# A change to a kernel

A Trainium2 kernel in Tile for eight cores. Each change is traced through the code before it is run; then its result is given, and at the end why.

## The inputs

From the reference program:

~~~python
D_MODEL = 1024
BATCH = 1
SEQ = 1024
DEPTH = 1
N_META = 16
BLOCK = 128
PAD_FRONT = BLOCK - N_META
WINDOW = 128
A_HEADS = 4
A_QK_DIM = 64
A_V_DIM = 2 * A_QK_DIM
A_WIDTH = A_HEADS * A_V_DIM
B_HEADS = 8
B_KV_HEADS = 2
B_GROUP = B_HEADS // B_KV_HEADS
B_HEAD_DIM = 64
B_WIDTH = B_HEADS * B_HEAD_DIM
B_KV_WIDTH = B_KV_HEADS * B_HEAD_DIM
N_BUCKETS = 32
MAX_DISTANCE = 128
N_BIAS_HEADS = A_HEADS + B_HEADS
EPS = 1e-6
NEG = -1e30
COLS = [A_HEADS * 2 * A_QK_DIM, A_HEADS * 2 * A_QK_DIM, A_WIDTH, A_WIDTH,
        B_WIDTH, B_KV_WIDTH, B_KV_WIDTH, B_WIDTH, D_MODEL, D_MODEL]
SPLITS = [int(v) for v in np.cumsum(COLS)[:-1]]
D_IN = int(sum(COLS))
kernel_name = "hybrid_diffattn_swa_gated_encoder"
_drawn_inputs = setup_float32
def setup_float32(seed: int = 0) -> dict:
    key = jax.random.key(0)
    ks = jax.random.split(key, 20)
    f32 = jnp.float32
    nrm = lambda k, shape, s: jax.random.normal(k, shape, f32) * s
    return {
        "x": nrm(ks[0], (BATCH, SEQ, D_MODEL), 1.0),
        "meta_tokens": nrm(ks[1], (N_META, D_MODEL), 1.0),
        "rel_bias": nrm(ks[2], (N_BUCKETS, N_BIAS_HEADS), 0.5),
        "pre_norm_g": 1.0 + nrm(ks[3], (DEPTH, D_MODEL), 0.01),
        "w_in": nrm(ks[4], (DEPTH, D_MODEL, D_IN), D_MODEL ** -0.5),
        "b_in": nrm(ks[5], (DEPTH, D_IN), 0.01),
        "lambda_q1": nrm(ks[6], (DEPTH, A_QK_DIM), 0.1),
        "lambda_k1": nrm(ks[7], (DEPTH, A_QK_DIM), 0.1),
        "lambda_q2": nrm(ks[8], (DEPTH, A_QK_DIM), 0.1),
        "lambda_k2": nrm(ks[9], (DEPTH, A_QK_DIM), 0.1),
        "subln_g": 1.0 + nrm(ks[10], (DEPTH, A_V_DIM), 0.01),
        "sink": nrm(ks[11], (DEPTH, B_HEADS), 0.5),
        "w_out_a": nrm(ks[12], (DEPTH, A_WIDTH, D_MODEL), A_WIDTH ** -0.5),
        "w_out_b": nrm(ks[13], (DEPTH, B_WIDTH, D_MODEL), B_WIDTH ** -0.5),
        "w_out": nrm(ks[14], (DEPTH, D_MODEL, D_MODEL), D_MODEL ** -0.5),
        "post_norm_g": 1.0 + nrm(ks[15], (DEPTH, D_MODEL), 0.01),
    }
def setup_float32(seed=0):
    import zlib
    import numpy as np
    out = dict(_drawn_inputs(seed))
    spreads = {}
    factors = {'pre_norm_g': 3.955,
     'lambda_q1': 2.953,
     'lambda_k2': 8.0,
     'subln_g': 42.779,
     'sink': 64.0,
     'post_norm_g': 46.146,
     'b_in': 4.591}
    for name, (base, spread) in spreads.items():
        noise = np.random.default_rng([zlib.crc32(name.encode()), seed]).standard_normal(out[name].shape)
        drawn = base * np.exp(spread * noise) if base else spread * noise
        out[name] = __import__('jax').numpy.asarray(drawn.astype(out[name].dtype))
    for name, factor in factors.items():
        out[name] = (out[name] * factor).astype(out[name].dtype)
    return out
def setup_inputs():
    return {k: jnp.asarray(v).astype(jnp.bfloat16) for k, v in setup_float32(0).items()}
~~~

## The kernel

This version passes the check below. Parts that the changes do not touch are left out, as marked.

~~~python
import numpy as np
import ml_dtypes
import concourse.bass as bass
import concourse.tile as tile
from concourse import mybir
from concourse.libnrt import get_dma_mask_from_physical, logical_to_physical_core_id, PhysicalAddress
from concourse.kernels.custom_comms.operand import DstId, remote_transfer
AF = mybir.ActivationFunctionType
OP = mybir.AluOpType
BF = mybir.dt.bfloat16
F32 = mybir.dt.float32
EPS = 1e-6
BIG = 1e30
M0 = 1040
MA = 2064
def input_shard_spec():
    return {"x": (None, ("core_b", "hbm"), None)}
def _bucket(rel):
    n = np.abs(rel)
    edges = np.array([12, 16, 23, 32, 46, 64, 91])
# ... lines 21 to 37 stand in the diff
    w_in = ins["w_in"][0]
    b_in = ins["b_in"]
    out = outs[0][0]
# ... lines 41 to 48 stand in the diff
    msk = np.zeros((4, 2, 128), np.float32)
    msk[0, 0, :112] = BIG
    msk[3, 1, :] = BIG
# ... lines 52 to 58 stand in the diff
        tc.sbuf_pool(name="per", bufs=1) as per,
        tc.sbuf_pool(name="wk", bufs=2) as wk,
        tc.psum_pool(name="ps", bufs=2) as psS,
        tc.psum_pool(name="pm", bufs=4) as psM,
        tc.manual_schedule(),
    ):
        def P(name, shape, dt=BF, tag=None):
            return per.tile(shape, dt, name=name, tag=tag or name)
        def big(shape, dt):
            t_ = wk.tile([128, 2080], F32, name="big", tag="big")
            n = int(np.prod(shape[1:]))
            v = t_[0:shape[0], 0:n] if dt == F32 else t_[0:shape[0], :].bitcast(dt)[:, 0:n]
            if len(shape) == 3:
                v = v.rearrange("p (a b) -> p a b", a=shape[1])
            return v
        def pm(shape, dt=F32):
            return psM.tile(shape, dt, name="m", tag="m")
        def psum2():
            return psS.tile([128, 2, 512], F32, name="s", tag="s")
        kall = P("kall", [128, 4, 2, 256])
        vall = P("vall", [128, 4, 2, 256])
# ... lines 80 to 121 stand in the diff
        wv3 = w_in.rearrange("(k p) c -> p k c", p=128)
        gated = []
        def gate(*tiles):
            for g_ in tiles:
                V.memset(g_[0:1, 0, 0:1], 0.0)
        def wtile(name, n):
            return P(name, [128, 8, n])
        def wload(t, segs):
            o = 0
            for off, w in segs:
# ... lines 132 to 140 stand in the diff
        wv = wtile("wv", 320)
        wload(wv, [(s * 256 + 1024, 256), (s * 64 + 2688, 64)])
        wqa = wtile("wqa", 256)
# ... lines 144 to 183 stand in the diff
                else:
# ... lines 185 to 255 stand in the diff
                    lg = arm.logical
                    r = lg % 8
                    psrc = int(arm) % 128
                    items = []
                    for (dr, dst, src, sem, n) in plan(r):
                        pd = logical_to_physical_core_id(lg - r + dr, arm.node_id_4, trn_type="TRN2")
                        items.append((get_dma_mask_from_physical(psrc, pd), pd, dst, src, sem, n))
                    items.sort(key=lambda it: bin(it[0]).count("1"))
                    taken = 0
                    tr = []
                    for (mask, pd, dst, src, sem, n) in items:
                        free = mask & ~taken
                        es = sorted((e for e in range(16) if free >> e & 1),
                                    key=lambda e: (e % 8 >= 4, e))[:n]
                        assert len(es) == n
                        m = sum(1 << e for e in es)
                        taken |= m
                        pa = PhysicalAddress.from_phys(pd)
                        tr.append(remote_transfer(dst_ids=[DstId(rid=pa.rid, pnc=pa.pnc)], dma_engine_mask=m,
                                                  remote_sem=sem.sem, src=src, dst=dst))
                    if tr:
# ... lines 277 to 283 stand in the diff
            EB = P("EB", [128, 2, 4, 384])
            woa, wob = P("woa", [128, 4, 512]), P("wob", [128, 4, 512])
            wo = P("wo", [128, 8, 1024])
            mk = P("mk", [128, 2, 128])
# ... lines 288 to 290 left out
            sy.dma_start(out=mk[:].rearrange("p a c -> p (a c)"), in_=c_msk[bass.ds(j, 1), :].partition_broadcast(128))
            sy.dma_start(out=nsink[:], in_=ins["sink"][:, bass.ds(s * 4, 4)].partition_broadcast(128))
            for i, nm_ in enumerate(["lambda_q1", "lambda_k1", "lambda_q2", "lambda_k2"]):
                sy.dma_start(out=lamv[:, i, :], in_=ins[nm_][:, :].partition_broadcast(128))
            sy.dma_start(out=E[:], in_=bass.AP(scrA, scrA[bass.ds(s * 2, 1), bass.ds(769 - j * 256, 1168)].offset,
                                               [[1, 128], [MA, 2], [1, 1168]]))
            def load_eb():
                for t in range(2):
                    sy.dma_start(out=EB[:, t], in_=bass.AP(scrS, scrS[bass.ds(s * 4, 1), 257:257 + 384].offset,
                                                           [[1, 128], [1024, 4], [1, 384]]))
            def load_woab(t, src):
                v = src.rearrange("(k p) c -> p k c", p=128)
                for i, off in enumerate([s * 2, 2 - s * 2]):
# ... lines 304 to 310 stand in the diff
                sy.dma_start(out=t[:, :, h * 256:(h + 1) * 256], in_=wv3[:, :, bass.ds(off + h * 256, 256)])
            grp = lambda r: [4 * (r // 4) + i for i in range(4)]
            def proj(w, h, n, m0=128):
                ps = pm([128, 512])
                for k in range(8):
                    T.matmul(ps[:, 0:n], lhsT=w[:, k, h * m0:(h + 1) * m0], rhs=hnT[:, k, 0:n], start=(k == 0), stop=(k == 7))
                return ps
            kas = P("kas", [128, 2, 256])
            for h in range(2):
                ps = proj(wka, h, 272)
                c = cols[:, C_KA + h:C_KA + h + 1]
                S.activation(out=kas[:, h, :], in_=ps[:, 0:256], func=AF.Identity, bias=c)
                for m in range(2):
                    V.tensor_scalar(out=kbd[m * 64:(m + 1) * 64, h, m * 16:(m + 1) * 16],
                                    in0=ps[m * 64:(m + 1) * 64, 256:272],
                                    scalar1=c[m * 64:(m + 1) * 64, :], scalar2=None, op0=OP.add)
            send(lambda r: [(d, kall[:, r % 4], kas[:], semK, 4) for d in grp(r)])
            cc.wait_inc(semK, 16, acquire=[kall[:]])
            neglam = P("neglam", [128, 1], F32)
            nsf = P("nsf", [128, 4], F32)
            lp = P("lp", [128, 2, 64], F32)
            ls = P("ls", [128, 2], F32)
            le = P("le", [128, 2], F32)
            V.tensor_tensor(out=lp[:], in0=lamv[:, 0::2, :], in1=lamv[:, 1::2, :], op=OP.mult)
# ... lines 335 to 342 stand in the diff
                c0 = [0, 128, 144][t]
                ps = pm([128, 512])
                for k in range(8):
                    T.matmul(ps[:, 0:320], lhsT=hnT[:, k, c0:c0 + 128], rhs=wv[:, k, :], start=(k == 0), stop=(k == 7))
                V.tensor_tensor(out=vas[:, t, :] if t < 2 else vam[:], in0=ps[:, 0:256], in1=vbias[:, 0:256], op=OP.add)
                V.tensor_tensor(out=kvb[:, t, 128:192], in0=ps[:, 256:320], in1=vbias[:, 256:320], op=OP.add)
            send(lambda r: [(d, vall[:, r % 4], vas[:], semV, 4) for d in grp(r)])
            cc.wait_inc(semV, 16, acquire=[vall[:]])
            V.tensor_tensor(out=neglam[:], in0=le[:, 1:2], in1=le[:, 0:1], op=OP.subtract)
            V.tensor_scalar(out=neglam[:], in0=neglam[:], scalar1=-(0.8 - 0.6), scalar2=None, op0=OP.add)
            qaT = P("qaT", [128, 2, 256])
# ... lines 354 to 367 stand in the diff
            S.activation(out=kvb[:, 2, 112:128], in_=ps[:, 256:272], func=AF.Identity, bias=ckb)
            def nbr(r):
                b, jj = 4 * (r // 4), r % 4
                lo = (b + jj - 1, kvnext[:], kvb[:, 0, :], semB, 8) if jj else (r, kvprev[:], kvb[:, 2, :], semB, 8)
                hi = (b + jj + 1, kvprev[:], kvb[:, 1, :], semB, 8) if jj < 3 else (r, kvnext[:], kvb[:, 0, :], semB, 8)
                return [lo, hi]
            send(nbr)
# ... lines 375 to 381 stand in the diff
                V.tensor_tensor(out=EB[:, 1, :, 256:384], in0=EB[:, 1, :, 256:384],
                                in1=mk[:, 1:2, :].broadcast_to([128, 4, 128]), op=OP.max)
            zs = P("zs", [128, 4, 256])
            def zproj(i):
                w, h, cb = (wza, i, C_ZA + i) if i < 2 else (wzb, i - 2, C_ZB + i - 2)
                ps = proj(w, h, 256)
                th = wk.tile([128, 256], BF, name="th")
# ... lines 389 to 395 stand in the diff
                S.activation(out=thg[:, i, :], in_=ps[:, 0:256], func=AF.Tanh, bias=hcols[:, C_G + i:C_G + i + 1], scale=0.5)
            ogs = [[P(f"ogs{t}{ab}", [128, 2, 128]) for ab in range(2)] for t in range(2)]
            class UnitA:
                def __init__(u, t, h):
                    u.t, u.h, u.sp = t, h, [None, None]
                def mm(u, hf):
                    t, h = u.t, u.h
                    q = qaT[:, h, t * 128:(t + 1) * 128]
                    u.sp[hf] = psum2()
                    for m in range(2):
                        T.matmul(u.sp[hf][:, m, :], lhsT=q[m * 64:m * 64 + 64, :],
                                 rhs=kall[m * 64:m * 64 + 64, 2 * hf:2 * hf + 2, h, :], start=True, stop=True)
                    if hf == 0:
                        u.sm = pm([128, 512])
                        T.matmul(u.sm[:, 0:32], lhsT=q, rhs=kbd[:, h, :], start=True, stop=True)
                        u.ssb = big([128, 2, 1040], F32)
                        u.mn = wk.tile([128, 3, 2], F32, name="mn")
                        u.l = wk.tile([128, 2], F32, name="l")
                def sx(u, hf, ms=(0, 1)):
                    off, h = 128 * (1 - u.t), u.h
                    for m in ms:
                        if hf == 0:
                            V.tensor_tensor_reduce(out=u.ssb[:, m, 0:16], in0=u.sm[:, m * 16:(m + 1) * 16], in1=E[:, h, off:off + 16],
                                                   scale=1.0, scalar=3e38, op0=OP.add, op1=OP.min, accum_out=u.mn[:, 0, m:m + 1])
                        c = 16 + 512 * hf
                        V.tensor_tensor_reduce(out=u.ssb[:, m, c:c + 512], in0=u.sp[hf][:, m, :], in1=E[:, h, off + c:off + c + 512],
                                               scale=1.0, scalar=u.mn[:, hf, m:m + 1], op0=OP.add, op1=OP.min,
                                               accum_out=u.mn[:, hf + 1, m:m + 1])
                        if hf == 1:
                            S.activation(out=Pp[h][:, m, 112:1152], in_=u.ssb[:, m, :], func=AF.Exp, bias=u.mn[:, 2, m:m + 1],
                                         scale=-1.0, accum_out=u.l[:, m:m + 1])
                def d(u):
                    rl = wk.tile([128, 2], F32, name="rl")
                    V.reciprocal(out=rl[:], in_=u.l[:])
                    V.tensor_tensor(out=rl[:, 1:2], in0=rl[:, 1:2], in1=neglam[:], op=OP.mult)
                    u.D = wk.tile([128, 2, 128], BF, name="D")
                    for m in range(2):
                        V.tensor_scalar(out=u.D[:, m, :], in0=J, scalar1=rl[:, m:m + 1], scalar2=None, op0=OP.mult)
                    u.aT = wk.tile([128, 9, 128], BF, name="aT", tag="pT")
                def tr(u, g):
                    pt = pm([128, 3, 128])
                    for b in range(3):
                        blk = 3 * g + b
                        for m in range(2):
                            T.matmul(pt[:, b, :], lhsT=Pp[u.h][:, m, blk * 128:(blk + 1) * 128], rhs=u.D[:, m, :],
                                     start=(m == 0), stop=(m == 1))
                    if g == 2:
                        u.ev = lambda: V.tensor_copy(out=u.aT[:, 3 * g:3 * g + 3, :], in_=pt[:])
                    else:
                        S.copy(out=u.aT[:, 3 * g:3 * g + 3, :], in_=pt[:])
                def o(u):
                    u.op = pm([128, 128])
                    for blk in range(9):
                        v = vam[:, u.h * 128:(u.h + 1) * 128] if blk == 0 else \
                            vall[:, (blk - 1) // 2, (blk - 1) % 2, u.h * 128:(u.h + 1) * 128]
                        T.matmul(u.op[:], lhsT=u.aT[:, blk, :], rhs=v, start=(blk == 0), stop=(blk == 8))
                def sq(u):
                    u.ss = wk.tile([128, 1], F32, name="ssA")
                    junk = wk.tile([128, 128], BF, name="junkA")
                    S.activation(out=junk[:], in_=u.op[:], func=AF.Square, accum_out=u.ss[:])
                def ms(u):
                    ms = wk.tile([128, 1], F32, name="msA")
                    V.tensor_scalar(out=ms[:], in0=u.ss[:], scalar1=1.0 / 128, scalar2=EPS, op0=OP.mult, op1=OP.add)
                    u.rs = wk.tile([128, 1], F32, name="rsA")
# ... lines 460 to 466 stand in the diff
                    T.transpose(pt[:], u.on[:], ID)
                    V.scalar_tensor_tensor(out=ogs[t][0][:, h, :], in0=pt[:], scalar=gsub[:],
                                           in1=zs[:, h, t * 128:(t + 1) * 128], op0=OP.mult, op1=OP.mult)
                    if h == 1:
                        og_send(t, 0)
            class UnitB:
                def __init__(u, t):
                    u.t = t
                def mm(u, pr):
                    t = u.t
                    if pr == 0:
                        u.sp = [None, None]
                        u.ssb = big([128, 4, 385], F32)
                        u.mn = wk.tile([128, 4], F32, name="mnb")
                        u.PB = wk.tile([128, 4, 385], BF, name="PB")
                    kb = [kvprev[:, 0:128], kvb[:, 0, 0:128], kvb[:, 1, 0:128]] if t == 0 else \
                         [kvb[:, 0, 0:128], kvb[:, 1, 0:128], kvnext[:, 0:128]]
                    sp = u.sp[pr] = psum2()
                    for c in ((1, 2, 0) if t == 0 else (0, 1, 2)):
                        for hh in range(2):
                            T.matmul(sp[:, hh, c * 128:(c + 1) * 128],
                                     lhsT=qbT[hh * 64:hh * 64 + 64, pr, t * 128:(t + 1) * 128],
                                     rhs=kb[c][hh * 64:hh * 64 + 64, :], start=True, stop=True)
                def sx(u, pr, ms=(0, 1)):
                    if pr == 0:
                        V.tensor_copy(out=u.ssb[:, :, 384:385], in_=nsf[:].unsqueeze(2))
                        u.pT = wk.tile([128, 4, 3, 128], BF, name="pTb", tag="pT")
                    for hh in ms:
                        h = 2 * pr + hh
                        V.tensor_tensor_reduce(out=u.ssb[:, h, 0:384], in0=u.sp[pr][:, hh, 0:384], in1=EB[:, u.t, h, :], scale=1.0,
                                               scalar=nsf[:, h:h + 1], op0=OP.add, op1=OP.min, accum_out=u.mn[:, h:h + 1])
                        S.activation(out=u.PB[:, h, :], in_=u.ssb[:, h, :], func=AF.Exp, bias=u.mn[:, h:h + 1], scale=-1.0)
                def d(u):
                    pass
                def tr(u, g):
                    if g == 2:
                        return
                    pt = pm([128, 2, 3, 128], BF)
                    for hh in range(2):
                        for b in range(3):
                            T.transpose(pt[:, hh, b, :], u.PB[:, 2 * g + hh, b * 128:(b + 1) * 128], J)
                    if g == 1:
                        u.ev = lambda: V.tensor_copy(out=u.pT[:, 2:4], in_=pt[:])
                    else:
                        S.copy(out=u.pT[:, 0:2], in_=pt[:])
# ... lines 512 to 524 left out
                def ms(u):
                    pass
                def nrm(u):
                    rl = wk.tile([128, 4], F32, name="rlb")
                    V.reciprocal(out=rl[:], in_=u.op[:, :, 64:65].rearrange("p h o -> p (h o)"))
                    u.on = wk.tile([128, 4, 64], BF, name="onb")
                    V.tensor_tensor(out=u.on[:], in0=u.op[:, :, 0:64], in1=rl[:].unsqueeze(2).broadcast_to([128, 4, 64]), op=OP.mult)
                def f2(u):
                    t = u.t
                    pt = pm([128, 2, 128], BF)
                    for pr in range(2):
                        T.transpose(pt[:, pr, :], u.on[:, 2 * pr:2 * pr + 2, :].rearrange("p h d -> p (h d)"), ID)
                    V.tensor_tensor(out=ogs[t][1][:], in0=pt[:], in1=zs[:, 2:4, t * 128:(t + 1) * 128], op=OP.mult)
                    og_send(t, 1)
            def og_send(t, ab):
                send(lambda r: [((r + 4) % 8, ogr[t][ab][:], ogs[t][ab][:], semO[t][ab], 8)])
                cc.wait_inc(semO[t][ab], 8, acquire=[ogr[t][ab][:]])
            mxs = {}
            def yhalf(t, ab):
                w = wob if ab else woa
                ps = pm([128, 4, 128])
                first = True
                for src, ko in ((ogs[t][ab], 0), (ogr[t][ab], 2)):
                    for c in range(4):
                        for k in range(2):
                            T.matmul(ps[:, c, :], lhsT=w[:, ko + k, c * 128:(c + 1) * 128], rhs=src[:, k, :],
                                     start=first, stop=(ko == 2 and k == 1 and c == 3), skip_group_check=True)
                            first = False
                m_ = wk.tile([128, 4, 128], BF, name=f"mx{ab}")
                for c in range(0, 4, 2):
                    V.scalar_tensor_tensor(out=m_[:, c:c + 2], in0=thg[:, 4 * ab + c:4 * ab + c + 2, t * 128:(t + 1) * 128],
                                           scalar=1.0, in1=ps[:, c:c + 2], op0=OP.add, op1=OP.mult)
                    if (t, 1 - ab) in mxs:
                        if c == 0:
                            mxs[t] = P(f"mix{t}", [128, 4, 128])
                        V.tensor_tensor(out=mxs[t][:, c:c + 2], in0=m_[:, c:c + 2], in1=mxs[t, 1 - ab][:, c:c + 2], op=OP.add)
                mxs[t, ab] = m_
            def mix_send(t):
# ... lines 563 to 588 stand in the diff
                    cs = slice(n * 512, (n + 1) * 512)
                    V.scalar_tensor_tensor(out=fo[:, cs], in0=zg[:, n, :], scalar=rs[:], in1=xt[:, t, cs], op0=OP.mult, op1=OP.add)
                    def after(r):
                        if r == 0:
                            cc.wait_inc(semF[t][n], 48, acquire=[orc[t][:, :, cs]])
                    send(lambda r: [(0, orc[t][:, r - 1, cs], fo[:, cs], semF[t][n], 16)] if r in (1, 2, 3) else [], after)
                with tc.If(pid == 0):
                    for n in range(2):
                        cs = slice(n * 512, (n + 1) * 512)
                        sy.dma_start(out=ov[t, :, 0, cs], in_=fo[:, cs])
                        sy.dma_start(out=ov[t, :, 1:4, cs], in_=orc[t][:, :, cs])
# ... lines 600 to 602 left out
            q = lambda h: (lambda: qproj(wqb, qbT, h, C_QB))
# ... lines 604 to 608 left out
            def late(i):
                if i == 0:
                    for h in range(2):
                        gate(wgb[:, :, h * 256:])
                        wload_h(wgb, s * 512 + 4352, h)
                elif i == 1:
                    for h in range(2):
                        gate(wga[:, :, h * 256:])
                        wload_h(wga, s * 512 + 3328, h)
                elif i == 2:
                    gate(woa)
# ... lines 620 to 630 left out
            for i, u in enumerate(units):
# ... lines 632 to 637 left out
                if prev2:
                    prev2.ms()
# ... lines 640 to 643 left out
                if prev:
                    for g_ in range(3):
                        prev.tr(g_)
# ... lines 647 to 652 left out
                if u:
                    u.sx(1, (1,))
                    if units[i + 1]:
                        units[i + 1].mm(0)
# ... lines 657 to 661 left out
                    mix_send(0)
                if prev:
                    prev.o()
                    prev.sq()
# ... lines 666 to 679 stand in the diff
~~~

## The check

Each version is built for the chip and then run in the instruction-level simulator with its race detector on. The run must end, and the outputs must be finite and agree with the reference within bounds. A version can fail by a data race, a semaphore race, a deadlock, NaN or inf, wrong values, a read of memory that it has not written, or a refusal by the build. The simulator fills memory that was never written with NaN and refuses most reads of bytes that still belong to an earlier tile. Tile gives a tile its slot at its first write; tiles of one tag take their slots in the order in which the code first writes them, while other ready work may be reordered; a deadlock over slots is found when the kernel is built.

## Change 1, to the kernel above

~~~diff
--- before.py
+++ after.py
@@ -21,17 +21,17 @@
     large = 8 + (n[:, None] >= edges[None, :]).sum(1)
     return np.where(rel > 0, 16, 0) + np.where(n < 8, n, large)
 def _selectors():
-    sel = np.zeros((2, 53, 28 + 384), np.float32)
+    sel = np.zeros((2, 45, 20 + 384), np.float32)
     for s in range(2):
         rows = [2 * s, 2 * s + 1, 4 + 2 * s, 5 + 2 * s, 12 + 2 * s, 13 + 2 * s, 16 + 2 * s, 17 + 2 * s,
                 22 + 2 * s, 23 + 2 * s] + [26 + 4 * s + i for i in range(4)] + [34 + 4 * s + i for i in range(4)]
-        rows += [51] + list(range(42, 50)) + [50]
+        rows += [43, 42]
         for c, r in enumerate(rows):
             sel[s, r, c] = 1.0
-        for i, r in enumerate([8 + 2 * s, 9 + 2 * s, 52]):
-            sel[s, r, 28 + 128 * i:28 + 128 * (i + 1)] = 1.0
+        for i, r in enumerate([8 + 2 * s, 9 + 2 * s, 44]):
+            sel[s, r, 20 + 128 * i:20 + 128 * (i + 1)] = 1.0
     return sel
-C_QA, C_KA, C_ZA, C_QB, C_ZB, C_G, C_KB, C_PRE, C_SUB = 0, 2, 4, 6, 8, 10, 18, 19, 27
+C_QA, C_KA, C_ZA, C_QB, C_ZB, C_G, C_KB, C_SUB = 0, 2, 4, 6, 8, 10, 18, 19
 def kernel(tc, ins, outs):
     nc = tc.nc
     x = ins["x"][0]
@@ -41,8 +41,6 @@
     POOL = [mybir.EngineType.Pool]
     V, S, G, T, sy = nc.vector, nc.scalar, nc.gpsimd, nc.tensor, nc.sync
     BFN = ml_dtypes.bfloat16
-    eye = np.eye(128, dtype=np.float32)
-    c_idj = nc.inline_tensor(np.concatenate([eye, eye[::-1], 2 * eye[::-1]], 1).astype(BFN), name="c_idj")
     oneh = np.zeros((32, 512), np.float32)
     oneh[_bucket(np.arange(-256, 256)), np.arange(512)] = -1.0
     c_oh = nc.inline_tensor(oneh.astype(BFN), name="c_oh")
@@ -52,7 +50,7 @@
     msk[:, 0, :] -= 0.0
     msk = np.where(msk > 0, BIG, -BIG)
     c_msk = nc.inline_tensor(msk.reshape(4, 256).astype(BFN), name="c_msk")
-    c_sel = nc.inline_tensor(_selectors().reshape(106, 412).astype(BFN), name="c_sel")
+    c_sel = nc.inline_tensor(_selectors().reshape(90, 404).astype(BFN), name="c_sel")
     scrA = nc.dram_tensor("scrA", [4, MA], BF)
     scrS = nc.dram_tensor("scrS", [8, 1024], BF)
     with (
@@ -80,42 +78,42 @@
         kvprev = P("kvprev", [128, 200])
         kvnext = P("kvnext", [128, 200])
         ogr = [[P(f"ogr{t}{ab}", [128, 2, 128]) for ab in range(2)] for t in range(2)]
+        yr0 = P("yr0", [128, 512])
         mixr = [P(f"mixr{t}", [128, 4, 128]) for t in range(2)]
         orc = [P(f"orc{t}", [128, 3, 1024]) for t in range(2)]
-        idj = P("idj", [128, 384])
         xt = P("xt", [128, 2, 1024])
         xm = P("xm", [16, 1024])
         oh = P("oh", [32, 512])
         relb = P("relb", [32, 12])
-        brow = P("brow", [53, 128])
+        brow = P("brow", [45, 128])
+        pg = P("pg", [8, 128])
+        warm = P("warm", [128, 512])
+        V.memset(warm[:], 0.0)
+        sy.dma_start(out=pg[:], in_=ins["pre_norm_g"].rearrange("o (r p) -> (o r) p", p=128))
+        S.dma_start(out=xm[:], in_=ins["meta_tokens"][:, :])
         for t in range(2):
             S.dma_start(out=xt[:, t, :], in_=x[t * 128:(t + 1) * 128, :])
-        S.dma_start(out=xm[:], in_=ins["meta_tokens"][:, :])
-        warm = P("warm", [128, 512])
-        V.memset(warm[:], 0.0)
         S.activation(out=warm[0:1, 0:1], in_=warm[0:1, 0:1], func=AF.Exp)
-        S.dma_start(out=idj[:], in_=c_idj[:, :])
+        idj = P("idj", [128, 384])
+        ones = P("ones", [128, 128])
         ID = idj[:, 0:128]
         J = idj[:, 128:256]
         J2 = idj[:, 256:384]
+        V.memset(ones[:], 1.0)
+        G.affine_select(out=ID, in_=ones[:], pattern=[[-1, 128]], compare_op=OP.is_equal, fill=0.0, base=0, channel_multiplier=1)
         G.dma_start(out=relb[:], in_=ins["rel_bias"][:, :])
         G.dma_start(out=oh[:], in_=c_oh[:, :])
-        G.dma_start(out=brow[0:42, :], in_=b_in.rearrange("o (r p) -> (o r) p", p=128))
-        G.dma_start(out=brow[42:50, :], in_=ins["pre_norm_g"].rearrange("o (r p) -> (o r) p", p=128))
-        G.dma_start(out=brow[50:51, :], in_=ins["subln_g"][:, :])
+        G.dma_start(out=brow[42:43, :], in_=ins["subln_g"][:, :])
+        G.affine_select(out=J, in_=ones[:], pattern=[[1, 128]], compare_op=OP.is_equal, fill=0.0, base=-127, channel_multiplier=1)
+        sy.dma_start(out=brow[0:42, :], in_=b_in.rearrange("o (r p) -> (o r) p", p=128))
         hnT = P("hnT", [128, 8, 272])
         mhalf = P("mhalf", [128, 2], F32)
         G.memset(mhalf[:], -0.5)
         LA = P("LA", [12, MA])
         LB = P("LB", [12, 1024])
-        G.memset(LB[:], BIG)
         kbd = P("kbd", [128, 2, 32])
-        G.memset(kbd[:], 0.0)
         kvb = P("kvb", [128, 3, 200])
-        G.memset(kvb[:], 2.0)
         Pp = [P(f"P{i}", [128, 2, 1152]) for i in range(2)]
-        for p_ in Pp:
-            G.memset(p_[:, :, 0:112], 0.0)
         pid = sy.partition_id()
         s = sy.snap(pid // 4)
         j = sy.snap(pid % 4)
@@ -132,9 +130,9 @@
                 sy.dma_start(out=t[:, :, o:o + w], in_=wv3[:, :, bass.ds(off, w)])
                 o += w
         bflat = b_in[0]
-        sel = P("sel", [53, 412])
-        sy.dma_start(out=sel[:], in_=c_sel[bass.ds(s * 53, 53), :])
-        sy.dma_start(out=brow[51:53, :].rearrange("r (a p) -> r a p", a=2),
+        sel = P("sel", [45, 404])
+        sy.dma_start(out=sel[:], in_=c_sel[bass.ds(s * 45, 45), :])
+        sy.dma_start(out=brow[43:45, :].rearrange("r (a p) -> r a p", a=2),
                      in_=bass.AP(b_in, bflat[bass.ds(s * 64 + 2560, 64)].offset, [[128, 2], [0, 2], [1, 64]]))
         wka = wtile("wka", 256)
         wload(wka, [(s * 256 + 512, 256)])
@@ -144,40 +142,32 @@
         wload(wqa, [(s * 256, 256)])
         wkb = wtile("wkb", 128)
         wload(wkb, [(s * 64 + 2560, 64), (s * 64 + 2560, 64)])
-        def bias_lines():
-            lps = pm([128, 512])
-            T.matmul(lps[0:12, :], lhsT=relb[:, :], rhs=oh[:, :], start=True, stop=True)
-            lin = P("lin", [12, 512])
-            S.copy(out=lin[:], in_=lps[0:12, :])
-            c_lo = M0 - 256
-            S.copy(out=LA[:, 0:c_lo], in_=lin[:, 0:1].broadcast_to([12, c_lo]))
-            S.copy(out=LA[:, c_lo:c_lo + 512], in_=lin[:])
-            S.copy(out=LA[:, c_lo + 512:MA], in_=lin[:, 511:512].broadcast_to([12, MA - c_lo - 512]))
-            S.copy(out=LB[:, 384:641], in_=lin[:, 128:385])
-        cols = P("cols", [128, 28], F32)
-        hcols = P("hcols", [128, 28], F32)
-        gpre = P("gpre", [128, 8])
+        wqb = wtile("wqb", 256)
+        wload(wqb, [(s * 256 + 2048, 256)])
+        c_lo = M0 - 256
+        lin = P("lin", [12, 512])
+        cols = P("cols", [128, 20], F32)
+        hcols = P("hcols", [128, 20], F32)
+        qcols = P("qcols", [128, 2], F32)
+        gpre = P("gpre", [128, 8], F32)
         gsub = P("gsub", [128, 1], F32)
         vbias = P("vbias", [128, 320])
-        def columns():
-            cols_ps = pm([128, 28])
-            T.matmul(cols_ps[:], lhsT=brow[:], rhs=sel[:, 0:28], start=True, stop=True)
-            vb_ps = pm([128, 384])
-            for i in range(3):
-                T.matmul(vb_ps[:, 128 * i:128 * (i + 1)], lhsT=sel[:, 28 + 128 * i:28 + 128 * (i + 1)], rhs=brow[:],
-                         start=True, stop=True)
-            V.tensor_copy(out=gpre[:], in_=cols_ps[:, C_PRE:C_PRE + 8])
-            V.tensor_copy(out=cols[:], in_=cols_ps[:])
-            V.tensor_scalar(out=hcols[:], in0=cols_ps[:], scalar1=0.5, scalar2=None, op0=OP.mult)
-            V.tensor_scalar(out=gsub[:], in0=cols_ps[:, C_SUB:C_SUB + 1], scalar1=0.4, scalar2=None, op0=OP.mult)
-            return vb_ps
+        def warm_mm(n):
+            wps = pm([128, 512])
+            for _ in range(n):
+                T.matmul(wps[:], lhsT=warm[:, 0:128], rhs=warm[:], start=True, stop=True)
         class Norm:
             def __init__(u, src, ntok, col0):
                 u.src, u.n, u.col0 = src, ntok, col0
+                u.ss = P(f"ss{col0}", [128, 1], F32)
+                u.ms = P(f"ms{col0}", [128, 1], F32)
+                u.rs = P(f"rs{col0}", [128, 1], F32)
+                u.rh = P(f"rh{col0}", [128, 1])
+                u.rl = P(f"rl{col0}", [128, 1], F32)
+                u.D = P(f"Dn{col0}", [128, 2, 128])
             def stat(u, on_dve=False):
                 n, src = u.n, u.src
                 bg = wk.tile([128, 1024], BF, name="junk", tag="pT")
-                u.ss = wk.tile([128, 1], F32, name="ss")
                 if on_dve:
                     V.tensor_tensor_reduce(out=bg[0:n, :], in0=src[0:n, :], in1=src[0:n, :], scale=1.0, scalar=0.0,
                                            op0=OP.mult, op1=OP.add, accum_out=u.ss[0:n, :])
@@ -185,71 +175,94 @@
                     S.activation(out=bg[0:n, :], in_=src[0:n, :], func=AF.Square, accum_out=u.ss[0:n, :])
             def rstd(u):
                 n = u.n
-                ms = wk.tile([128, 1], F32, name="ms", bufs=3)
-                V.tensor_scalar(out=ms[0:n, :], in0=u.ss[0:n, :], scalar1=1.0 / 1024, scalar2=EPS, op0=OP.mult, op1=OP.add)
-                u.rs = wk.tile([128, 1], F32, name="rs", bufs=3)
-                G.tensor_tensor(out=u.rs[0:n, :], in0=ms[0:n, :], in1=mhalf[0:n, 0:1], op=OP.pow)
-            def diag(u):
+                G.tensor_scalar(out=u.ms[0:n, :], in0=u.ss[0:n, :], scalar1=1.0 / 1024, scalar2=EPS, op0=OP.mult, op1=OP.add)
+                G.tensor_tensor(out=u.rs[0:n, :], in0=u.ms[0:n, :], in1=mhalf[0:n, 0:1], op=OP.pow)
+            def diag(u, e):
                 n = u.n
-                rh = wk.tile([128, 1], BF, name="rh")
-                V.tensor_copy(out=rh[0:n, :], in_=u.rs[0:n, :])
-                rl = wk.tile([128, 1], F32, name="rl0")
-                V.tensor_tensor(out=rl[0:n, :], in0=u.rs[0:n, :], in1=rh[0:n, :], op=OP.subtract)
-                u.D = wk.tile([128, 2, 128], BF, name="Dn", bufs=3)
-                V.tensor_tensor(out=u.D[0:n, 0, 0:n], in0=ID[0:n, 0:n], in1=rh[0:n, :].broadcast_to([n, n]), op=OP.mult)
-                V.tensor_scalar(out=u.D[0:n, 1, 0:n], in0=ID[0:n, 0:n], scalar1=rl[0:n, :], scalar2=None, op0=OP.mult)
-            def mm(u):
-                n, src = u.n, u.src
-                u.pt = psum2()
+                e.tensor_copy(out=u.rh[0:n, :], in_=u.rs[0:n, :])
+                e.tensor_tensor(out=u.rl[0:n, :], in0=u.rs[0:n, :], in1=u.rh[0:n, :], op=OP.subtract)
+                e.tensor_tensor(out=u.D[0:n, 0, 0:n], in0=ID[0:n, 0:n], in1=u.rh[0:n, :].broadcast_to([n, n]), op=OP.mult)
+                e.tensor_scalar(out=u.D[0:n, 1, 0:n], in0=ID[0:n, 0:n], scalar1=u.rl[0:n, :], scalar2=None, op0=OP.mult)
+            def tr(u):
+                u.pt = pm([128, 8, 128], BF)
+                for k in range(8):
+                    T.transpose(u.pt[:, k, :], u.src[:, k * 128:(k + 1) * 128], ID)
+            def bc(u):
+                u.rb = pm([128, 128])
+                for m in range(2):
+                    T.matmul(u.rb[:], lhsT=ones[:], rhs=u.D[:, m, :], start=(m == 0), stop=(m == 1))
+            def mul(u):
                 for kk in range(2):
-                    pv = u.pt[:, kk, :].rearrange("p (k n) -> p k n", k=4)
-                    for k in range(4):
-                        for m in range(2):
-                            T.matmul(pv[:, k, 0:n], lhsT=src[0:n, (4 * kk + k) * 128:(4 * kk + k + 1) * 128],
-                                     rhs=u.D[0:n, m, 0:n], start=(m == 0), stop=(m == 1))
-            def evac(u):
-                n = u.n
-                for kk in range(2):
-                    pv = u.pt[:, kk, :].rearrange("p (k n) -> p k n", k=4)
-                    V.tensor_tensor(out=hnT[:, 4 * kk:4 * kk + 4, u.col0:u.col0 + n], in0=pv[:, :, 0:n],
-                                    in1=gpre[:, 4 * kk:4 * kk + 4].unsqueeze(2).broadcast_to([128, 4, n]), op=OP.mult)
+                    V.tensor_tensor(out=hnT[:, 4 * kk:4 * kk + 4, u.col0:u.col0 + 128], in0=u.xg[:, 4 * kk:4 * kk + 4, :],
+                                    in1=u.rb[:].unsqueeze(1).broadcast_to([128, 4, 128]), op=OP.mult)
         nm, n0, n1 = Norm(xm, 16, 256), Norm(xt[:, 0, :], 128, 0), Norm(xt[:, 1, :], 128, 128)
-        def warm_mm(n):
-            wps = pm([128, 512])
-            for _ in range(n):
-                T.matmul(wps[:], lhsT=warm[:, 0:128], rhs=warm[:], start=True, stop=True)
-        warm_mm(8)
+        warm_mm(3)
         n0.stat()
-        n1.stat(True)
-        nm.stat()
+        nm.stat(True)
+        gps = pm([128, 8], BF)
+        T.transpose(gps[:], pg[:], ID[0:8, 0:8])
+        V.tensor_copy(out=gpre[:], in_=gps[:])
+        nm.rstd()
         n0.rstd()
-        n0.diag()
+        n0.tr()
+        n0.xg = big([128, 8, 128], F32)
+        V.tensor_tensor(out=n0.xg, in0=n0.pt[:], in1=gpre[:].unsqueeze(2).broadcast_to([128, 8, 128]), op=OP.mult)
+        n1.stat()
+        n1.tr()
+        nm.diag(G)
         n1.rstd()
-        n1.diag()
-        nm.rstd()
-        n0.mm()
-        vb_ps = columns()
-        nm.diag()
-        n1.mm()
-        n0.evac()
-        bias_lines()
+        n1.xg = big([128, 8, 128], F32)
+        for k in range(8):
+            S.activation(out=n1.xg[:, k, :], in_=n1.pt[:, k, :], func=AF.Copy, scale=gpre[:, k:k + 1])
+        lps = psum2()
+        T.matmul(lps[0:12, 0, :], lhsT=relb[:, :], rhs=oh[:, :], start=True, stop=True)
+        S.copy(out=lin[:], in_=lps[0:12, 0, :])
+        n0.diag(V)
+        n0.bc()
+        mps = psum2()
+        for k in range(8):
+            for m in range(2):
+                T.matmul(mps[:, 0, k * 16:(k + 1) * 16], lhsT=xm[:, k * 128:(k + 1) * 128], rhs=nm.D[0:16, m, 0:16],
+                         start=(m == 0), stop=(m == 1))
+        cols_ps = psum2()
+        T.matmul(cols_ps[:, 0, 0:20], lhsT=brow[:], rhs=sel[:, 0:20], start=True, stop=True)
+        for i in range(3):
+            T.matmul(cols_ps[:, 1, 128 * i:128 * (i + 1)], lhsT=sel[:, 20 + 128 * i:20 + 128 * (i + 1)], rhs=brow[:],
+                     start=True, stop=True)
+        n1.diag(V)
+        n1.bc()
         warm_mm(3)
-        nm.mm()
-        warm_mm(2)
-        n1.evac()
-        nm.evac()
-        V.tensor_copy(out=vbias[:], in_=vb_ps[:, 0:320])
+        n0.mul()
+        V.tensor_tensor(out=hnT[:, :, 256:272], in0=mps[:, 0, 0:128].rearrange("p (k n) -> p k n", k=8),
+                        in1=gpre[:].unsqueeze(2).broadcast_to([128, 8, 16]), op=OP.mult)
+        n1.mul()
+        V.tensor_copy(out=cols[:], in_=cols_ps[:, 0, 0:20])
+        V.tensor_copy(out=vbias[:], in_=cols_ps[:, 1, 0:320])
+        V.tensor_scalar(out=hcols[:], in0=cols[:], scalar1=0.5, scalar2=None, op0=OP.mult)
+        V.tensor_scalar(out=gsub[:], in0=cols[:, C_SUB:C_SUB + 1], scalar1=0.4, scalar2=None, op0=OP.mult)
+        V.tensor_scalar(out=qcols[:], in0=cols[:, C_QB:C_QB + 2], scalar1=-0.125, scalar2=None, op0=OP.mult)
+        V.tensor_scalar(out=J2, in0=J, scalar1=2.0, scalar2=None, op0=OP.mult)
+        G.memset(LB[:], BIG)
+        S.copy(out=LA[:, 0:c_lo], in_=lin[:, 0:1].broadcast_to([12, c_lo]))
+        S.copy(out=LA[:, c_lo:c_lo + 512], in_=lin[:])
+        S.copy(out=LA[:, c_lo + 512:MA], in_=lin[:, 511:512].broadcast_to([12, MA - c_lo - 512]))
+        S.copy(out=LB[:, 384:641], in_=lin[:, 128:385])
+        G.memset(kbd[:], 0.0)
+        G.memset(kvb[:], 2.0)
+        for p_ in Pp:
+            G.memset(p_[:, :, 0:112], 0.0)
         G.dma_start(out=scrA[:, :], in_=LA[0:4, :])
         G.dma_start(out=scrS[:, :], in_=LB[4:12, :])
         with tc.collective(
             replica_groups=[list(range(8))],
             shared_outs=[kall[:], vall[:], kvprev[:], kvnext[:]] + [o[:] for tt in ogr for o in tt]
-            + [y[:] for y in mixr] + [o[:] for o in orc],
-            sems=13,
+            + [yr0[:]] + [y[:] for y in mixr] + [o[:] for o in orc],
+            sems=14,
         ) as cc:
             semK, semV, semB = cc.sems[0:3]
             semO = [cc.sems[3:5], cc.sems[5:7]]
             semM = cc.sems[7:9]
+            semY = cc.sems[13]
             semF = [cc.sems[9:11], cc.sems[11:13]]
             def send(plan, after=None):
                 for arm in tc.SwitchCoreId(POOL, n=256):
@@ -277,7 +290,6 @@
                         cc.remote_dma_fused(tr)
                     if after:
                         after(r)
-            wqb = wtile("wqb", 256)
             wza, wzb = wtile("wza", 256), wtile("wzb", 256)
             wgb, wga = wtile("wgb", 512), wtile("wga", 512)
             E = P("E", [128, 2, 1168])
@@ -304,7 +316,9 @@
                     sy.dma_start(out=t[:, 2 * i:2 * i + 2, :], in_=v[:, bass.ds(off, 2), bass.ds(s * 512, 512)])
             def load_wo(i):
                 wov = ins["w_out"][0].rearrange("(k p) c -> p k c", p=128)
-                sy.dma_start(out=wo[:, 4 * i:4 * i + 4, :], in_=wov[:, bass.ds(s * 4 if i == 0 else 4 - s * 4, 4), :])
+                for n, c in enumerate([s * 512, 512 - s * 512]):
+                    sy.dma_start(out=wo[:, 4 * i:4 * i + 4, n * 512:(n + 1) * 512],
+                                 in_=wov[:, bass.ds(s * 4 if i == 0 else 4 - s * 4, 4), bass.ds(c, 512)])
             def load_gpost():
                 sy.dma_start(out=gpost[:], in_=ins["post_norm_g"][:, :].partition_broadcast(128))
             def wload_h(t, off, h):
@@ -335,8 +349,8 @@
             V.tensor_reduce(out=ls[:], in_=lp[:], axis=mybir.AxisListType.X, op=OP.add)
             S.activation(out=le[:], in_=ls[:], func=AF.Exp)
             V.tensor_scalar(out=nsf[:], in0=nsink[:], scalar1=-1.0, scalar2=None, op0=OP.mult)
-            gate(wqb)
-            wload(wqb, [(s * 256 + 2048, 256)])
+            gate(wza)
+            wload(wza, [(s * 256 + 1536, 256)])
             vas = P("vas", [128, 2, 256])
             vam = P("vam", [128, 256])
             for t in range(3):
@@ -354,14 +368,17 @@
             qbT = P("qbT", [128, 2, 256])
             def qproj(w, dst, h, cb):
                 ps = proj(w, h, 256)
-                V.tensor_scalar(out=dst[:, h, :].rearrange("p (t q) -> p t q", t=2),
-                                in0=ps[:, 0:256].rearrange("p (t q) -> p t q", t=2)[:, :, ::-1],
-                                scalar1=cols[:, cb + h:cb + h + 1], scalar2=-0.125, op0=OP.add, op1=OP.mult)
+                o_ = dst[:, h, :].rearrange("p (t q) -> p t q", t=2)
+                i_ = ps[:, 0:256].rearrange("p (t q) -> p t q", t=2)[:, :, ::-1]
+                if cb == C_QB:
+                    S.activation(out=o_, in_=i_, func=AF.Identity, bias=qcols[:, h:h + 1], scale=-0.125)
+                else:
+                    V.tensor_scalar(out=o_, in0=i_, scalar1=cols[:, cb + h:cb + h + 1], scalar2=-0.125, op0=OP.add, op1=OP.mult)
             for h in range(2):
                 qproj(wqa, qaT, h, C_QA)
                 if h == 0:
-                    gate(wza)
-                    wload(wza, [(s * 256 + 1536, 256)])
+                    gate(wzb)
+                    wload(wzb, [(s * 256 + 2816, 256)])
             ps = proj(wkb, 0, 272)
             ckb = cols[:, C_KB:C_KB + 1]
             S.activation(out=kvb[:, 0:2, 0:128], in_=ps[:, 0:256].rearrange("p (t q) -> p t q", t=2), func=AF.Identity, bias=ckb)
@@ -375,7 +392,6 @@
             cc.wait_inc(semB, 16, acquire=[kvprev[:], kvnext[:]])
             V.memset(EB[0:1, 0, 0, 0:1], 0.0)
             load_eb()
-            wload(wzb, [(s * 256 + 2816, 256)])
             def setup_b():
                 V.tensor_tensor(out=EB[:, 0, :, 0:128], in0=EB[:, 0, :, 0:128],
                                 in1=mk[:, 0:1, :].broadcast_to([128, 4, 128]), op=OP.max)
@@ -389,7 +405,7 @@
                 S.activation(out=th[:], in_=ps[:, 0:256], func=AF.Tanh, bias=hcols[:, cb:cb + 1], scale=0.5)
                 zb = wk.tile([128, 256], BF, name="zb")
                 S.activation(out=zb[:], in_=ps[:, 0:256], func=AF.Identity, bias=cols[:, cb:cb + 1])
-                V.scalar_tensor_tensor(out=zs[:, i, :], in0=th[:], scalar=1.0, in1=zb[:], op0=OP.add, op1=OP.mult)
+                G.scalar_tensor_tensor(out=zs[:, i, :], in0=th[:], scalar=1.0, in1=zb[:], op0=OP.add, op1=OP.mult)
             thg = P("thg", [128, 8, 256])
             def gproj(i):
                 ps = proj(wga if i < 4 else wgb, i % 4, 256)
@@ -460,7 +476,7 @@
                     G.tensor_tensor(out=u.rs[:], in0=ms[:], in1=mhalf[:, 0:1], op=OP.pow)
                 def nrm(u):
                     u.on = wk.tile([128, 128], BF, name="onA")
-                    V.tensor_scalar(out=u.on[:], in0=u.op[:], scalar1=u.rs[:], scalar2=None, op0=OP.mult)
+                    S.activation(out=u.on[:], in_=u.op[:], func=AF.Copy, scale=u.rs[:])
                 def f2(u):
                     t, h = u.t, u.h
                     pt = pm([128, 128], BF)
@@ -563,26 +579,36 @@
                 send(lambda r: [((r + 4) % 8, mixr[t][:], mxs[t][:], semM[t], 8)])
                 cc.wait_inc(semM[t], 8, acquire=[mixr[t][:]])
             ys = {}
-            def wo_mm(t, half):
+            def wo_mm(t, half, ncol=2):
                 if half == 0:
-                    ys[t] = [pm([128, 512]) for _ in range(2)]
+                    ys[t] = [pm([128, 512]) for _ in range(ncol)]
                 src = mixr[t] if half else mxs[t]
-                for n in range(2):
+                for n in range(ncol):
                     for k in range(4):
                         T.matmul(ys[t][n][:], lhsT=src[:, k, :], rhs=wo[:, 4 * half + k, n * 512:(n + 1) * 512],
                                  start=(half == 0 and k == 0), stop=(half == 1 and k == 3), skip_group_check=True)
+            def y_send():
+                yo = P("yo", [128, 512])
+                S.copy(out=yo[:], in_=ys[0][0][:])
+                send(lambda r: [((r + 4) % 8, yr0[:], yo[:], semY, 8)])
+                cc.wait_inc(semY, 8, acquire=[yr0[:]])
+                ys[0].append(yr0)
             def final(t):
                 zg = big([128, 2, 512], F32)
-                junk = wk.tile([128, 512], BF, name="junkF")
                 ss = wk.tile([128, 2], F32, name="ssF")
-                for n in range(2):
-                    S.activation(out=junk[:], in_=ys[t][n][:], func=AF.Square, scale=0.5 / 32.0, accum_out=ss[:, n:n + 1])
+                ms = wk.tile([128, 1], F32, name="msF")
+                rs = wk.tile([128, 1], F32, name="rsF")
+                def z_(n):
                     V.scalar_tensor_tensor(out=zg[:, n, :], in0=ys[t][n][:], scalar=0.5, in1=gpost[:, n * 512:(n + 1) * 512],
                                            op0=OP.mult, op1=OP.mult)
-                ms = wk.tile([128, 1], F32, name="msF")
+                for n in range(2):
+                    junk = wk.tile([128, 512], BF, name="junkF")
+                    S.activation(out=junk[:], in_=ys[t][n][:], func=AF.Square, scale=0.5 / 32.0, accum_out=ss[:, n:n + 1])
+                    if n == 0:
+                        z_(0)
                 V.scalar_tensor_tensor(out=ms[:], in0=ss[:, 0:1], scalar=EPS, in1=ss[:, 1:2], op0=OP.add, op1=OP.add)
-                rs = wk.tile([128, 1], F32, name="rsF")
                 G.tensor_tensor(out=rs[:], in0=ms[:], in1=mhalf[:, 0:1], op=OP.pow)
+                z_(1)
                 fo = P(f"fo{t}", [128, 1024])
                 ov = out.rearrange("(j t p) f -> t p j f", j=4, t=2)
                 for n in range(2):
@@ -666,14 +692,14 @@
                 prev2, prev = prev, u
             B[1].ms()
             B[1].nrm()
-            wo_mm(0, 0)
+            wo_mm(0, 0, 1)
             B[1].f2()
-            wo_mm(0, 1)
+            wo_mm(0, 1, 1)
+            y_send()
             yhalf(1, 0)
             yhalf(1, 1)
             mix_send(1)
+            wo_mm(1, 0)
             final(0)
-            wo_mm(1, 0)
-            warm_mm(4)
             wo_mm(1, 1)
             final(1)
~~~

### Trace

1. The hunks, in order.
- `_selectors`, `C_*`: 53 rows become 45, 28 columns become 20, and the `C_PRE` columns go.
- `c_idj` goes; `c_sel` is reshaped to (90, 404).
- Set-up: new `yr0`, `pg`, `ones`; `ID` and `J` come from `G.affine_select`; three kinds of memset move later.
- `sel` and `brow` offsets change; `wqb` is loaded early.
- `bias_lines` and `columns` are inlined; `gpre` becomes F32; `qcols` is new.
- `Norm` is rewritten: `tr`, `bc`, `mul`, per-norm tiles, G or V for `diag`, PSUM tags "m" and "s", SBUF tag "big".
- Collective: `yr0` joins `shared_outs`, 14 semaphores, `semY`.
- `load_wo` splits its columns; the `wza`, `wzb` loads move.
- `qproj` for B and `UnitA.nrm` go to S; `zs` goes to G.
- `wo_mm` gets `ncol`; `y_send` is new; `final` and the tail are reordered.

2. Do the selector rows still name the right biases? The column list is 10 + 4 + 4 + 2 = 20 entries. Position 18 is row 43 (`C_KB`) and position 19 is row 42 (`C_SUB`). `brow[0:42]` holds 5376 = 42 × 128 biases, row 42 holds `subln_g`, and rows 43 and 44 hold the slices at 2560 + 64s and 2688 + 64s, each doubled. The value columns use 8+2s, 9+2s and 44, at 20 to 404. Two shards of 45 rows make 90. All 45 rows of the contraction are written, so no NaN enters `cols_ps`.

3. Are the identity and its flip right? `pattern=[[-1, 128]]`, base 0, multiplier 1 tests p − i = 0. `J` tests p + i − 127 = 0, which is the reversed eye. Both read `ones`, memset by V first, and `V.tensor_scalar(out=J2, in0=J, scalar1=2.0` rebuilds the third block. Operands are in SBUF, as the Trainium skill's GPSIMD page requires of that engine.

4. Norm arithmetic. `pg` is [8,128]; `T.transpose(gps[:], pg[:], ID[0:8, 0:8])` gives gpre[p, k] = g[128k + p], matching `x[:, k*128:...]` transposed. `n0.pt` is 8 × 128 × 2 = 2048 bytes, one bank, BF out for BF in. The PSUM page says a 2-byte transpose writes whole words in pairs; runs of 128 or 8 contiguous elements are even and aligned, and transposes overwrite. `bc` computes ones.T @ D, so rb[p, n] = rs[n] on all partitions, split into a BF high part and the remainder. `mul` gives x·g·rs. For meta, `lhsT=xm[:, k*128...]` with the 16×16 diagonals gives [128,16] per k, then times `gpre`. Only `D[0:16, m, 0:16]` is written and only that is read.

5. Does `start` of a later k in `mps` destroy an earlier k? The PSUM page says `first_mm` clears bits, not data; each pair is finished before the next begins, in disjoint columns. Closed. `cols_ps[:, 0]` and `cols_ps[:, 1]` lie in separate banks, each column group a single matmul.

6. PSUM slots early on. Tag "m", four slots: warm 1, gps 2, n0.pt 3, n1.pt 4, n0.rb needs warm's end, n1.rb needs gpre's copy, the second warm needs `n0.xg`, and the first `proj` tiles need n1.xg, the second warm's end or the two `mul` calls. All those readers are earlier in the code. Tag "s": lps, mps, then cols_ps, which waits for `S.copy(out=lin[:]...)`. S order is n0.stat, n1.stat, eight `n1.xg` copies, lin; these need only gpre, `n1.tr`, the `lps` matmul and the loads. T reaches cols after n0.bc and mps, which need `n0.diag(V)` and `nm.diag(G)`.

7. Could V and G wait on each other? V: nm.stat, gpre, n0.xg, n0.diag, n1.diag. G: nm.rstd, n0.rstd, nm.diag, n1.rstd. Each waits only for an instruction earlier in the text: n0.diag for n0.rstd, n1.diag for n1.rstd, which waits for S. The third "pT" junk waits for the slot of one of the first two, which n0.stat and nm.stat only write. No cycle. The two `big` tiles are both freed by `mul`.

8. Operands moved between engines. `qproj` B: −0.125·in + (−0.125·b) equals the old (in + b)·(−0.125); `qcols` is written before it. `AF.Copy` takes `scale=gpre[:, k:k + 1]` and `scale=u.rs[:]`, [128,1] F32; the ScalarE page allows per-partition pointer scales with SBUF or PSUM inputs. `G.scalar_tensor_tensor` reads `th`, `zb` and writes `zs`, all SBUF; whether Pool has this opcode the Trainium skill does not say, and nothing printed forbids it. Its placement ahead of the reads in `f2` is by program order.

9. Moved memsets. `kbd`, `kvb`, `Pp` and `LB` are all cleared before the first partial write in the text: LB before `S.copy(out=LB[:, 384:641]...)`, kbd before the `kas` loop. `wqb` is loaded whole before `qproj`; `wzb` is gated and loaded before `zproj`; the old later load is gone.

10. `load_wo` and the half result. Columns 0–511 of `wo` now hold `s*512`, and 512–1023 hold `512 - s*512`. Row chunks stay own first. Core r computes `ys[0][0]` over both K halves for its own column half, rounds it to BF `yo`, and sends it to (r+4)%8. On r = 0..3, s = 0, so `ys[0] = [columns 0-511, yr0 = columns 512-1023]`, matching `gpost` and `xt`. Are cores 4–7 wrong? There the halves are swapped against `gpost`. But only `r in (1, 2, 3)` sends `fo` and only `pid == 0` stores, so that result is never delivered. For t = 1, cores 0–3 have the natural order.

11. `semY`: index 13 of 14, not in 9:13. One sender with n = 8, and `cc.wait_inc(semY, 8, acquire=[yr0[:]])`, the same count as `semM`. One increment set, one wait. `yr0` has no earlier reader, `yo` is a single-use tile. Every core sends before it waits, and the send depends on `mixr[0]`, received in the earlier `mix_send(0)`; no cross-core cycle arises.

12. Tail slots, tag "m". `ys[0][0]` stays live until `final(0)`, which now follows `wo_mm(1, 0)`. Would the new tiles need its slot? Live at `wo_mm(1, 0)`: `ys[0][0]` and the two `ys[1]` tiles, three of four; f2's tile and both yhalf tiles are drained by V before. If slots went round in a ring, the old tail would already have made yhalf(1, 1) wait on a `ys[0]` tile whose reader followed it on V, a cycle; slots therefore come from those free. Even a T wait on `final(0)` would be one-way, since `final(0)` reads nothing of `ys[1]`.

13. `final`: `z_(1)` for t = 0 takes `yr0` and `gpost`, both SBUF from partition 0; `S` reads `yr0` after the acquire. `junkF` is two tiles per call on two slots. `ss` columns are both written before `ms`. `zg[:, 1]` is written before the `fo` loop.

14. SBUF: `yr0` 1024, `yo` 1024, `pg` 256 and `ones` 256 are the main growth, under 3 KiB; the `Dn` bytes (3 × 512) only move pools. The listed tiles come to roughly 206,000 bytes against about 212,800, though some allocations lie in left-out lines.

15. Weighing: the arithmetic, slots, counts and orders all close. The riskiest new access is the read of `yr0` in `final(0)`, closed by `cc.wait_inc(semY, 8, acquire=[yr0[:]])`. Residual doubt rests on build acceptance of the Pool `scalar_tensor_tensor` and on the space total. The forecast is a pass.

Verdict before the run: it passes the check (chance of passing: 82 in 100).

### Result

The version was refused by the build.

~~~text
ValueError: I-1277: Engine Pool is invalid for TensorScalarPtr instruction. Must be DVE. A scalar_tensor_tensor runs only on the Vector engine (DVE), and the compiler refuses the program. Use nc.vector.scalar_tensor_tensor
~~~

## Trying a fix

The message says that Pool is invalid for the TensorScalarPtr instruction of a scalar_tensor_tensor, which only DVE runs. Change 1 sets this off in `zproj`: it turns `V.scalar_tensor_tensor(out=zs[:, i, :], in0=th[:], scalar=1.0, in1=zb[:], op0=OP.add, op1=OP.mult)` into the `G.` form. All its operands are in SBUF, so memory reach is not at fault; the opcode is. Steps 8 and 15 left exactly this acceptance open. A repair must form (th + 1) * zb on an engine that has the operation. Splitting it into two Pool instructions would either round th + 1 to BF or need another F32 tile, so the engine of this one line goes back to V. Every other printed scalar_tensor_tensor is already on V.

~~~diff
--- before.py
+++ after.py
@@ -406,5 +406,5 @@
                 zb = wk.tile([128, 256], BF, name="zb")
                 S.activation(out=zb[:], in_=ps[:, 0:256], func=AF.Identity, bias=cols[:, cb:cb + 1])
-                G.scalar_tensor_tensor(out=zs[:, i, :], in0=th[:], scalar=1.0, in1=zb[:], op0=OP.add, op1=OP.mult)
+                V.scalar_tensor_tensor(out=zs[:, i, :], in0=th[:], scalar=1.0, in1=zb[:], op0=OP.add, op1=OP.mult)
             thg = P("thg", [128, 8, 256])
             def gproj(i):
~~~

The line is again the form that the passing kernel built, with the same operands, rounding and tiles, and V waits only for the two earlier S writes of th and zb. It adds no space and no count. What remains is a fault that the refusal hid: the pointer scalar of `G.tensor_scalar` in `nm.diag(G)`, the affine_select calls, the SBUF total, or the new exchange on `semY`. These look sound, so a pass is likelier than not. Chance of passing: 84 in 100.

The patched version passed the check.

The pass confirms that the refused line was the only fault the check meets. The patch, which was not run on a chip, cures it and gives up one part of the change, the move of the `zs` product to Pool. "would either round th + 1 to BF or need another F32 tile" is false: th * zb formed first, then + zb, rounds the product instead and needs no new tile.

## Why change 1 failed

The rule that decides the case is that a `scalar_tensor_tensor` runs only on the Vector engine, and it comes from the message. Before the change the instruction in `zproj` was called through `V`, which is `nc.vector`, and that alone protected it. Shapes, memory and order play no part: its operands are SBUF tiles.

On a chip. The build refuses this version, so no program exists and nothing reaches a chip.

The trace in hindsight. Step 8 went wrong. It quoted the deciding instruction, left open whether Pool has the opcode, and closed with "nothing printed forbids it". Absence of a rule was taken as permission, and step 15 named the same doubt yet still forecast a pass. The printed code gave a hint, though no proof: every printed `scalar_tensor_tensor` before the change stood on `V`, so the Pool form had no precedent in the printed lines.

Step 14 sums the listed tiles to "roughly 206,000 bytes" and admits left-out allocations, so it could not establish that everything fits; the patched version, which allocates the same tiles, shows that it does.

To carry over. When a change moves an instruction to another engine, check that this engine accepts that very opcode, not only that its operands lie in memory it can reach. A `scalar_tensor_tensor` has to stay on the Vector engine, even where all its operands are in SBUF.
